# Adaptive-norm block with Fourier mixing, windowed attention and expert-choice MoE

A Trainium2 kernel in Tile, and a series of changes to it. Each change is traced through the code, then its result is given.

The kernel normalises the input with `ada` scale and shift, projects it, and runs a DFT mix by repeated halving on four channel groups and a windowed attention with sinks over eight blocks of 128 tokens. An output projection, a router softmax and sixteen experts of 128 tokens each follow, with expert results scatter-added into `out2`. Nearly every large matmul is done by `mm3`, which takes operands split into a high and a low part and sums three products in PSUM. Tiles come from pools whose tags share a fixed number of slots, and intermediate rows pass through DRAM tiles such as `md`, `hTd` and `h2d`. The scheduler orders engines by the recorded accesses to each tile, and a slot is handed on only after every access to its earlier tile.

## The inputs

The reference program's inputs, by name, type and shape:

~~~text
x: float32 [1, 1024, 1024]
c: float32 [1, 1024]
rel_bias: float32 [32, 8]
w_ada: float32 [1, 1024, 6144]
b_ada: float32 [1, 6144]
norm_mix_g: float32 [1, 1024]
norm_ffn_g: float32 [1, 1024]
w_in: float32 [1, 1024, 1280]
w_fourier: float32 [1, 8, 64, 64]
b_fourier: float32 [1, 8, 64]
q_norm_g: float32 [1, 64]
k_norm_g: float32 [1, 64]
sink: float32 [1, 8]
w_out: float32 [1, 1024, 1024]
w_router: float32 [1, 1024, 16]
w_gate: float32 [1, 16, 1024, 1024]
w_up: float32 [1, 16, 1024, 1024]
w_down: float32 [1, 16, 1024, 1024]
~~~

## The kernel

This version passes the check below.

~~~python
import math
from contextlib import ExitStack
import numpy as np
import concourse.bass as bass
import concourse.tile as tile
from concourse import mybir
from concourse._compat import with_exitstack
F32 = mybir.dt.float32
F32R = mybir.dt.float32r
BF = mybir.dt.bfloat16
I32 = mybir.dt.int32
AF = mybir.ActivationFunctionType
OP = mybir.AluOpType
AX = mybir.AxisListType
D = 1024
S = 1024
NT = 8
KC = 8
HD = 64
NH = 8
NE = 16
CAP = 128
EPS = 1e-6
NEG = -1.0e30
RAW1, RAW2, RAW3 = 3, 3, 4
@with_exitstack
def block_kernel(ctx: ExitStack, tc: tile.TileContext, t_in, out, dbg=None):
    nc = tc.nc
    PE, ACT, DVE, POOL, SP = nc.tensor, nc.scalar, nc.vector, nc.gpsimd, nc.sync
    def dump(name, ap):
        if dbg and name in dbg:
            SP.dma_start(dbg[name], ap)
    x = t_in["x"][0]
    w_ada, b_ada = t_in["w_ada"][0], t_in["b_ada"]
    w_in, w_out = t_in["w_in"][0], t_in["w_out"][0]
    w_gate, w_up, w_down = t_in["w_gate"][0], t_in["w_up"][0], t_in["w_down"][0]
    out2 = out[0]
    def pool(name, bufs=1, space=None, **kw):
        if space is None:
            return tc.tile_pool(name=name, bufs=bufs, reuse_waits="tile", **kw)
        return tc.tile_pool(name=name, bufs=bufs, space=space, **kw)
    cst = ctx.enter_context(pool("cst"))
    dram = ctx.enter_context(pool("dram", space=bass.MemoryType.DRAM))
    ps = ctx.enter_context(pool("ps", bufs=2, space=bass.MemoryType.PSUM))
    raw1 = ctx.enter_context(pool("raw1", bufs=RAW1))
    def pt(name="pt"):
        return ps.tile([128, 512], F32, name=name, tag="pt", bufs=2)
    def banks(stack, name, **tags):
        p = stack.enter_context(pool(name, space=bass.MemoryType.PSUM))
        return [lambda t=t, n=n: p.tile([128, 512], F32, name=t, tag=t, bufs=n) for t, n in tags.items()]
    def mm3(o, lh, ll, rh, rl, start, stop):
        PE.matmul(o, lh, rh, start=start, stop=False)
        PE.matmul(o, ll, rh, start=False, stop=False)
        PE.matmul(o, lh, rl, start=False, stop=stop)
    def split(hi, lo, src, eng=None):
        ACT.activation(hi, src, AF.Copy)
        (eng or DVE).tensor_tensor(lo, src, hi.bitcast(F32), op=OP.subtract)
    def raw(shape):
        return raw1.tile(shape, F32, name="raw", tag="raw")
    ident = cst.tile([128, 128], F32, name="ident")
    c_t = cst.tile([128, 8], F32, name="c_t")
    c_act = cst.tile([128, 8], F32, name="c_act")
    cols = cst.tile([128, 4, 8], F32, name="cols")
    ng1c, bscc, bshc, bfc = (cols[:, i, :] for i in range(4))
    ones = cst.tile([128, 128], F32, name="ones")
    mhalf = cst.tile([128, 16], F32, name="mhalf")
    G1c = cst.tile([128, 8], F32, name="G1c")
    sh1c = cst.tile([128, 8], F32, name="sh1c")
    g2_r = cst.tile([128, D], F32, name="g2_r")
    aff = cst.tile([128, NT, NE], F32, name="aff")
    SP.dma_start(c_t, t_in["c"].rearrange("b (p j) -> (b p) j", j=8))
    ACT.activation(c_act, c_t, AF.Silu)
    POOL.memset(ones, 1.0)
    POOL.memset(mhalf, -0.5)
    md = dram.tile([4, D], F32, name="md")
    hTd = dram.tile([NT, 128, 8, 128], F32, name="hTd")
    ydf = dram.tile([NT, 128, 4, 128], F32, name="ydf")
    yda = [dram.tile([128, 4, 128], F32, name=f"yda{t}") for t in range(NT)]
    h2d = dram.tile([S, D], F32, name="h2d")
    def mac(acc, u, n, j0):
        for j in range(n):
            w = c_act[:, j0 + j:j0 + j + 1]
            if j0 + j == 0:
                DVE.tensor_scalar(acc, u[:, j, :], w, None, op0=OP.mult)
            else:
                DVE.scalar_tensor_tensor(acc, u[:, j, :], w, acc, op0=OP.mult, op1=OP.add)
    def ada_row(pool_, part, cc, f):
        col = part * 1024 + cc * 512
        acc = pool_.tile([128, 512], F32, name="racc", bufs=1)
        for jh in range(2):
            u = raw([128, 4, 512])
            SP.dma_start(u, w_ada_v[:, jh * 4:jh * 4 + 4, col:col + 512])
            f(acc, u, 4, jh * 4)
        br = pool_.tile([1, 512], F32, name="br", bufs=1)
        SP.dma_start(br, b_ada[:, col:col + 512])
        p = pt()
        PE.matmul(p[0:1], ones[:, 0:1], acc, start=True, stop=True)
        DVE.tensor_tensor(br, p[0:1], br, op=OP.add)
        SP.dma_start(md[part - 2:part - 1, cc * 512:cc * 512 + 512], br)
    w_ada_v = w_ada.rearrange("(p j) c -> p j c", j=8)
    w_in_v = w_in.rearrange("(k p) c -> p k c", p=128)
    def rms(pool_, src, name):
        junk = pool_.tile([128, D], BF, name="junk", bufs=1)
        ss = pool_.tile([128, 1], F32, name=name + "s", bufs=3)
        ACT.activation(junk, src, AF.Square, accum_out=ss)
        DVE.tensor_scalar(ss, ss, 1.0 / D, EPS, op0=OP.mult, op1=OP.add)
        rs = pool_.tile([128, 1], F32, name=name + "r", bufs=3)
        POOL.tensor_tensor(rs, ss, mhalf[:, 0:1], op=OP.pow)
        return rs
    p_u = ExitStack()
    p_1 = ExitStack()
    ust = p_u.enter_context(pool("ust", side="right"))
    u_n = [ust.tile([128, 512], F32, name=f"un{t}") for t in range(4)]
    pa, = banks(p_u, "psA", pa=6)
    NA = 6
    p1 = p_1.enter_context(pool("p1"))
    xs = [None] * NT
    xs[6:] = [p1.tile([128, D], F32, name=f"xt{t}") for t in (6, 7)]
    wu_h = [p1.tile([128, 512], F32R, name=f"wuh{k}") for k in range(8)]
    wu_l = [p1.tile([128, 512], F32R, name=f"wul{k}") for k in range(8)]
    def load_x(t):
        SP.dma_start(xs[t], x[t * 128:(t + 1) * 128, :])
        rs = rms(p1, xs[t], "x")
        DVE.tensor_scalar(xs[t], xs[t], rs, None, op0=OP.mult)
    def norm_cols(kc, n, tp):
        hf = p1.tile([128, n, 128], F32, name=f"hf{n}", tag=f"hf{n}", bufs=2)
        hfv = hf.rearrange("p a b -> p (a b)")
        ACT.activation(hfv, tp[:, :n * 128], AF.Identity, scale=G1c[:, kc:kc + 1], bias=sh1c[:, kc:kc + 1])
        hi = p1.tile([128, n, 128], F32R, name=f"hh{n}", tag=f"hh{n}", bufs=2)
        lo = p1.tile([128, n, 128], F32R, name=f"hl{n}", tag=f"hl{n}", bufs=2)
        split(hi, lo, hf, POOL)
        return hf, hi, lo
    with ExitStack() as ph:
        p1x = ph.enter_context(pool("p1x"))
        xs[:6] = [p1x.tile([128, D], F32, name=f"xt{t}") for t in range(NA)]
        load_x(0)
        SP.dma_start(ident, t_in["k_ident"])
        SP.dma_start(ng1c, t_in["norm_mix_g"].rearrange("l (j p) -> p (l j)", p=128))
        SP.dma_start(bshc, b_ada[:, 0:1024].rearrange("l (j p) -> p (l j)", p=128))
        SP.dma_start(bscc, b_ada[:, 1024:2048].rearrange("l (j p) -> p (l j)", p=128))
        SP.dma_start(bfc[:, 0:4], t_in["b_fourier"].rearrange("l (j a) d -> (a d) (l j)", a=2))
        DVE.tensor_scalar(bscc, bscc, 1.0, None, op0=OP.add)
        acc_u = [pa() for _ in range(NA)]
        for kc in range(8):
            mc = []
            for part in (1, 0):
                u = p1x.tile([128, 8, 128], F32, name="mraw", tag="mraw", bufs=4)
                SP.dma_start(u, w_ada_v[:, :, part * 1024 + kc * 128:part * 1024 + kc * 128 + 128])
                acc = p1x.tile([128, 128], F32, name=f"macc{part}", bufs=2)
                mac(acc, u, 8, 0)
                mc.append(acc)
            r = raw([128, 512])
            SP.dma_start(r, w_in_v[:, kc, 0:512])
            split(wu_h[kc], wu_l[kc], r, POOL)
            if kc == 0:
                for t in range(1, NA):
                    load_x(t)
            mp = pt()
            for i in range(2):
                PE.matmul(mp[:, 2 * i:2 * i + 2], mc[i], ones[:, 0:2], start=True, stop=True)
            DVE.scalar_tensor_tensor(G1c[:, kc:kc + 1], mp[:, 0:1], bscc[:, kc:kc + 1], ng1c[:, kc:kc + 1],
                                     op0=OP.add, op1=OP.mult)
            DVE.tensor_tensor(sh1c[:, kc:kc + 1], mp[:, 2:3], bshc[:, kc:kc + 1], op=OP.add)
            tps = []
            for t0, n in ((0, 4), (4, 2)):
                tp = pt()
                for i in range(n):
                    PE.transpose(tp[:, i * 128:i * 128 + 128], xs[t0 + i][:, kc * 128:kc * 128 + 128], ident)
                tps.append((t0, n, tp))
            for t0, n, tp in tps:
                hf, hi, lo = norm_cols(kc, n, tp)
                SP.dma_start(hTd[t0:t0 + n, :, kc, :].rearrange("t p c -> p t c"), hf)
                for i in range(n):
                    mm3(acc_u[t0 + i], hi[:, i, :], lo[:, i, :], wu_h[kc], wu_l[kc], kc == 0, kc == 7)
        for t in (6, 7):
            load_x(t)
    pf = p_u.enter_context(pool("pf", side="right"))
    dh, dl = [], []
    for i, (rows, wid) in enumerate(((512, 512), (256, 256), (128, 128), (128, 128))):
        n = rows // 128
        r = raw([128, n, wid])
        SP.dma_start(r, t_in[f"k_dft{i}"].rearrange("(j p) c -> p j c", p=128))
        h = pf.tile([128, n, wid], F32R, name=f"dh{i}")
        l = pf.tile([128, n, wid], F32R, name=f"dl{i}")
        split(h, l, r)
        dh.append(h)
        dl.append(l)
    cs = pf.tile([128, 2, 128], F32, name="cs")
    SP.dma_start(cs, t_in["k_cs"].rearrange("a p c -> p a c"))
    wf = pf.tile([128, 4, 128], F32, name="wf")
    POOL.memset(wf, 0.0)
    for g in range(8):
        o = (g % 2) * 64
        SP.dma_start(wf[o:o + 64, g // 2, o:o + 64], t_in["w_fourier"][0, g])
    Af = pf.tile([128, 4, 128], F32, name="Af")
    ABh = pf.tile([128, 2, 4, 128], F32R, name="ABh")
    ABl = pf.tile([128, 2, 4, 128], F32R, name="ABl")
    for i in range(2):
        p = pa()
        for cc in range(4):
            PE.matmul(p[:, cc * 128:cc * 128 + 128], cs[:, i, :], wf[:, cc, :], start=True, stop=True)
        p = p.rearrange("p (a b) -> p a b", b=128)
        if i == 0:
            DVE.tensor_copy(Af, p)
        split(ABh[:, i], ABl[:, i], p)
    def hilo(name, a, b):
        r = pf.tile([128, 512], F32, name="fd", bufs=2)
        DVE.tensor_tensor(r, a, b, op=OP.subtract)
        h = pf.tile([128, 512], F32R, name=name + "h")
        l = pf.tile([128, 512], F32R, name=name + "l")
        split(h, l, r)
        return h, l
    def plus(name, a, b, eng):
        r = pf.tile([128, 512], F32, name=name, bufs=2 if name == "fd" else 1)
        eng.tensor_tensor(r, a, b, op=OP.add)
        return r
    st, u1, b1s = {}, {}, []
    def level1(j, acc):
        st[0, j] = hilo(f"f0{j}", u_n[j], acc)
        u1[j] = plus(f"u1{j}", u_n[j], acc, DVE)
    def mm_level1(j):
        h, l = st[0, j]
        for cc in range(4):
            mm3(b1s[cc], h[:, cc * 128:cc * 128 + 128], l[:, cc * 128:cc * 128 + 128], dh[0][:, j, :], dl[0][:, j, :],
                j == 0, j == 3)
    for j in (0, 1):
        ACT.activation(u_n[j], acc_u[j], AF.Copy)
        level1(j, acc_u[j + 4])
    for j in (2, 3):
        ACT.activation(u_n[j], acc_u[j], AF.Copy)
    acc2 = [pa(), pa()]
    b1s.extend(pa() for _ in range(4))
    for kc in range(8):
        tp = pt()
        for i in range(2):
            PE.transpose(tp[:, i * 128:i * 128 + 128], xs[6 + i][:, kc * 128:kc * 128 + 128], ident)
        hf, hi, lo = norm_cols(kc, 2, tp)
        SP.dma_start(hTd[6:8, :, kc, :].rearrange("t p c -> p t c"), hf)
        for i in range(2):
            mm3(acc2[i], hi[:, i, :], lo[:, i, :], wu_h[kc], wu_l[kc], kc == 0, kc == 7)
        if kc in (2, 5):
            mm_level1(kc // 3)
        if kc % 2 == 0:
            ada_row(p1, 2 + kc // 4, kc // 2 % 2, mac)
    for j in (2, 3):
        level1(j, acc2[j - 2])
    p_1.close()
    p_w = ExitStack()
    pw = p_w.enter_context(pool("pw"))
    wq_h = pw.tile([128, 8, 512], F32R, name="wqh")
    wq_l = pw.tile([128, 8, 512], F32R, name="wql")
    wk_h = pw.tile([128, 8, 256], F32R, name="wkh")
    wk_l = pw.tile([128, 8, 256], F32R, name="wkl")
    def load_qkv():
        for k0 in range(0, 8, 4):
            r = raw([128, 4, 512])
            SP.dma_start(r, w_in_v[:, k0:k0 + 4, 512:1024])
            split(wq_h[:, k0:k0 + 4], wq_l[:, k0:k0 + 4], r)
        r = raw([128, 8, 256])
        SP.dma_start(r, w_in_v[:, :, 1024:1280])
        split(wk_h, wk_l, r)
    for j in (2, 3):
        mm_level1(j)
    for j in range(2):
        st[1, j] = hilo(f"f1{j}", u1[j], u1[j + 2])
    u11 = [plus(f"u1b{j}", u1[j], u1[j + 2], POOL) for j in range(2)]
    st[2, 0] = hilo("f2", u11[0], u11[1])
    u111 = plus("fd", u11[0], u11[1], DVE)
    f3h = pf.tile([128, 512], F32R, name="f3h")
    f3l = pf.tile([128, 512], F32R, name="f3l")
    split(f3h, f3l, u111)
    st[3, 0] = f3h, f3l
    p512 = pf.tile([128, 4, 2], F32, name="p512")
    zero2 = pf.tile([128, 2], F32, name="zero2")
    POOL.memset(zero2, 0.0)
    pqs = {}
    def dft(cc):
        b1, b2 = b1s[cc], pa()
        for lev, bank, off, wid, n in ((1, b2, 0, 256, 2), (2, b2, 256, 128, 1), (3, b2, 384, 128, 1)):
            for j in range(n):
                h, l = st[lev, j]
                mm3(bank[:, off:off + wid], h[:, cc * 128:cc * 128 + 128], l[:, cc * 128:cc * 128 + 128],
                    dh[lev][:, j, :], dl[lev][:, j, :], j == 0, j == n - 1)
        ph_ = pf.tile([128, 2, 512], F32R, name="pqh", bufs=2)
        pl_ = pf.tile([128, 2, 512], F32R, name="pql", bufs=2)
        DVE.tensor_copy(p512[:, cc, :], b2[:, 448:449].to_broadcast([128, 2]))
        for o in (ph_, pl_):
            DVE.tensor_copy(o[:, 1, 448:450], zero2)
        for bank, off, dst, wid in ((b1, 0, 0, 256), (b2, 0, 256, 128), (b2, 256, 384, 64)):
            v = bank[:, off:off + 2 * wid].rearrange("p (a b) -> p a b", a=2)
            split(ph_[:, :, dst:dst + wid], pl_[:, :, dst:dst + wid], v)
        split(ph_[:, 0, 448:512], pl_[:, 0, 448:512], b2[:, 384:448])
        split(ph_[:, 1, 449:512], pl_[:, 1, 449:512], b2[:, 449:512])
        pqs[cc] = (ph_, pl_)
    def chan(cc):
        ph_, pl_ = pqs.pop(cc)
        qa, qb = pa(), pa()
        mm3(qa, ABh[:, 0, cc], ABl[:, 0, cc], ph_[:, 0], pl_[:, 0], True, True)
        mm3(qb, ABh[:, 1, cc], ABl[:, 1, cc], ph_[:, 1], pl_[:, 1], True, True)
        ya = pf.tile([128, 512], F32, name="ya", bufs=1)
        ACT.activation(ya, qa, AF.Identity, bias=bfc[:, cc:cc + 1])
        y = pf.tile([128, S], F32, name="yf", bufs=1)
        for off, n, k0, kstep in ((0, 256, 1, 2), (256, 128, 2, 4), (384, 64, 4, 8), (448, 64, 0, 8)):
            DVE.tensor_tensor(y[:, k0:k0 + (n - 1) * kstep + 1:kstep], ya[:, off:off + n], qb[:, off:off + n],
                              op=OP.subtract)
            if k0 == 0:
                off, n, k0 = off + 1, n - 1, 8
            DVE.tensor_tensor(y[:, S - k0:S - k0 - (n - 1) * kstep - 1:-kstep], ya[:, off:off + n],
                              qb[:, off:off + n], op=OP.add)
        p5 = pt()
        PE.matmul(p5[:, 0:2], Af[:, cc, :], p512[:, cc, :], start=True, stop=True)
        ACT.activation(y[:, 512:513], p5[:, 0:1], AF.Identity, bias=bfc[:, cc:cc + 1])
        SP.dma_start(ydf[:, :, cc, :].rearrange("t p c -> p t c"), y.rearrange("p (t c) -> p t c", c=128))
    for cc in range(5):
        if cc < 4:
            dft(cc)
        if cc == 1:
            load_qkv()
        if cc:
            chan(cc - 1)
    p_u.close()
    with ExitStack() as ph:
        at = ph.enter_context(pool("at", side="right"))
        pj, lgb, ypb = banks(ph, "psB", pj=2, lg=3, yp=1)
        qg = at.tile([128, 64], F32, name="qg")
        SP.dma_start(qg, t_in["q_norm_g"].to_broadcast([128, 64]))
        kg = at.tile([128, 64], F32, name="kg")
        SP.dma_start(kg, t_in["k_norm_g"].to_broadcast([128, 64]))
        gg = at.tile([128, 64], F32, name="gg")
        DVE.scalar_tensor_tensor(gg, qg, HD ** -0.5, kg, op0=OP.mult, op1=OP.mult)
        sink = at.tile([128, NH], F32, name="sink")
        SP.dma_start(sink, t_in["sink"].to_broadcast([128, NH]))
        rb = at.tile([32, 8], F32, name="rb")
        SP.dma_start(rb, t_in["rel_bias"])
        oh = at.tile([32, 512], F32, name="oh", tag="racc", bufs=1)
        SP.dma_start(oh, t_in["k_bucket"])
        brow = at.tile([8, 512], F32, name="brow")
        SP.dma_start(brow, t_in["k_band"].to_broadcast([8, 512]))
        p = pt()
        PE.matmul(p[:8], rb, oh, start=True, stop=True)
        DVE.tensor_tensor(brow, p[:8], brow, op=OP.add)
        bd = dram.tile([8, 512], F32, name="bd")
        SP.dma_start(bd, brow)
        bd2 = dram.tile([128, 8, 512], F32, name="bd2")
        SP.dma_start(bd2, bd[None, :, :].to_broadcast([128, 8, 512]))
        bias = at.tile([128, 8, 384], F32, name="bias")
        SP.dma_start(bias, bass.AP(tensor=bd2.tensor, offset=bd2.offset + 127,
                                   ap=[[8 * 512 - 1, 128], [512, 8], [1, 384]]))
        khi = at.tile([128, 2, S], F32R, name="khi")
        klo = at.tile([128, 2, S], F32R, name="klo")
        zero = at.tile([128, 3, 64], F32, name="zero")
        POOL.memset(zero, 0.0)
        fr, qks, qn = {}, {}, {}
        vring = [(at.tile([128, 320], F32R, name=f"vh{i}"), at.tile([128, 320], F32R, name=f"vl{i}")) for i in range(5)]
        for hl_ in vring:
            for o in hl_:
                POOL.tensor_copy(bass.AP(tensor=o.tensor, offset=o.offset, ap=[list(o.ap[0]), [128, 3], [1, 64]]),
                                 zero)
        vs = [vring[t % 5] for t in range(NT)]
        def proj(t):
            hf = at.tile([128, 8, 128], F32, name="hf", bufs=2)
            SP.dma_start(hf, hTd[t])
            hh, hl = [], []
            for b in range(2):
                hh.append(at.tile([128, 4, 128], F32R, name="hh", bufs=4))
                hl.append(at.tile([128, 4, 128], F32R, name="hl", bufs=4))
                split(hh[b], hl[b], hf[:, 4 * b:4 * b + 4])
            ak, aq = pj(), pj()
            for acc, wh, wl, wid in ((ak, wk_h, wk_l, 256), (aq, wq_h, wq_l, 512)):
                for kc in range(8):
                    mm3(acc[:, :wid], hh[kc // 4][:, kc % 4, :], hl[kc // 4][:, kc % 4, :], wh[:, kc, :],
                        wl[:, kc, :], kc == 0, kc == 7)
            h, l = vs[t]
            hv, lv = (o[:, 64:320].rearrange("p (a b) -> p a b", b=128)[:, :, 0:64] for o in (h, l))
            split(hv, lv, ak[:, 128:256].rearrange("p (a b) -> p a b", b=64))
            sq = at.tile([128, 640], F32, name="sq", bufs=1)
            ACT.activation(sq[:, 512:], ak[:, :128], AF.Square)
            ACT.activation(sq[:, :512], aq, AF.Square)
            qs = at.tile([128, 10], F32, name="qs", bufs=2)
            DVE.tensor_reduce(qs, sq.rearrange("p (h d) -> p h d", d=64), axis=AX.X, op=OP.add)
            DVE.tensor_scalar(qs, qs, 1.0 / HD, EPS, op0=OP.mult, op1=OP.add)
            qr = at.tile([128, 10], F32, name="qr", bufs=2)
            POOL.tensor_tensor(qr, qs, mhalf[:, :10], op=OP.pow)
            q_n = at.tile([128, 512], F32, name="qn", bufs=3)
            DVE.tensor_tensor(q_n.rearrange("p (h d) -> p h d", d=64), aq.rearrange("p (h d) -> p h d", d=64),
                              qr[:, :8, None].to_broadcast([128, 8, 64]), op=OP.mult)
            qn[t] = q_n
            kk = at.tile([128, 2, 64], F32, name="kk", bufs=1)
            DVE.tensor_tensor(kk, ak[:, :128].rearrange("p (h d) -> p h d", d=64),
                              qr[:, 8:10, None].to_broadcast([128, 2, 64]), op=OP.mult)
            kd = at.tile([128, 2, 2, 64], F32, name="kd", bufs=2)
            for dup in range(2):
                POOL.tensor_tensor(kd[:, :, dup, :], kk, gg[:, None, :].to_broadcast([128, 2, 64]), op=OP.mult)
            p = pt()
            for kv in range(2):
                PE.transpose(p[:, kv * 128:kv * 128 + 128], kd[:, kv].rearrange("p a d -> p (a d)"), ident)
            split(khi[:, :, t * 128:t * 128 + 128], klo[:, :, t * 128:t * 128 + 128],
                  p[:, :256].rearrange("p (a b) -> p a b", b=128))
        def span(t):
            return [b for b in (t - 1, t, t + 1) if 0 <= b < NT]
        def qprep(t, kv):
            pq = pt()
            for hp in range(2):
                PE.transpose(pq[:, hp * 128:hp * 128 + 128], qn[t][:, (kv * 2 + hp) * 128:(kv * 2 + hp + 1) * 128], ident)
            qk = at.tile([128, 2, 2, 128], F32R, name="qk", bufs=2)
            pqv = pq[:, :256].rearrange("p (a b) -> p a b", b=128)
            for par in range(2):
                hi_r = slice(par * 64, par * 64 + 64)
                lo_r = slice(64 - par * 64, 128 - par * 64)
                ACT.activation(qk[hi_r, :, par, :], pqv[hi_r], AF.Copy)
                DVE.tensor_tensor(qk[lo_r, :, par, :], pqv[hi_r], qk[hi_r, :, par, :].bitcast(F32), op=OP.subtract)
            qks[t, kv] = qk
        def front(t, kv):
            blocks = span(t)
            k0 = blocks[0] * 128
            wid = len(blocks) * 128
            j0 = k0 - (t - 1) * 128
            qk = qks.pop((t, kv))
            m = at.tile([128, 4], F32, name="m", bufs=4)
            negm = at.tile([128, 4], F32, name="negm", bufs=4)
            den = at.tile([128, 4], F32, name="den", bufs=4)
            es = at.tile([128, 4], F32, name="es", bufs=4)
            rin = at.tile([128, 4], F32, name="rin", bufs=4)
            sk = sink[:, kv * 4:kv * 4 + 4]
            sbs = []
            for i in range(4):
                lg = lgb()
                PE.matmul(lg[:, :wid], qk[:, i // 2, i % 2, :], khi[:, kv, k0:k0 + wid], start=True, stop=False)
                PE.matmul(lg[:, :wid], qk[:, i // 2, i % 2, :], klo[:, kv, k0:k0 + wid], start=False, stop=True)
                sb = at.tile([128, 384], F32, name="sb", bufs=16)
                DVE.tensor_tensor_reduce(sb[:, :wid], lg[:, :wid], bias[:, kv * 4 + i, j0:j0 + wid], 1.0,
                                         sk[:, i:i + 1], op0=OP.add, op1=OP.max, accum_out=m[:, i:i + 1])
                sbs.append(sb)
            DVE.tensor_scalar(negm, m, -1.0, None, op0=OP.mult)
            DVE.tensor_tensor(es, sk, m, op=OP.subtract)
            ACT.activation(es, es, AF.Exp)
            for i in range(4):
                ACT.activation(sbs[i][:, :wid], sbs[i][:, :wid], AF.Exp, bias=negm[:, i:i + 1],
                               accum_out=den[:, i:i + 1])
            DVE.tensor_tensor(den, den, es, op=OP.add)
            DVE.reciprocal(rin, den)
            for i in range(4):
                eng = DVE if i < 2 else POOL
                eng.tensor_scalar(sbs[i][:, :wid], sbs[i][:, :wid], rin[:, i:i + 1], None, op0=OP.mult)
            fr[t, kv] = sbs
        def back(t, kv):
            blocks = span(t)
            sbs = fr.pop((t, kv))
            yp = ypb()
            for bi, b in enumerate(blocks):
                pp = pt()
                for s_, i in enumerate((0, 2, 1, 3)):
                    PE.transpose(pp[:, s_ * 128:s_ * 128 + 128], sbs[i][:, bi * 128:bi * 128 + 128], ident)
                ph_ = at.tile([128, 512], F32R, name="pth", bufs=3)
                pl_ = at.tile([128, 512], F32R, name="ptl", bufs=3)
                split(ph_, pl_, pp)
                for par in range(2):
                    c0 = 64 + kv * 128 - par * 64
                    rs_ = slice(par * 256, par * 256 + 256)
                    mm3(yp[:, :256], vs[b][0][:, c0:c0 + 128], vs[b][1][:, c0:c0 + 128], ph_[:, rs_], pl_[:, rs_],
                        bi == 0 and par == 0, bi == len(blocks) - 1 and par == 1)
            ya = at.tile([128, 2, 128], F32, name="ya", bufs=2)
            ACT.activation(ya, yp[:, :256].rearrange("p (a b) -> p a b", b=128), AF.Copy)
            SP.dma_start(yda[t][:, kv * 2:kv * 2 + 2, :], ya)
        units = [(t, kv) for t in range(NT) for kv in range(2)]
        proj(0)
        proj(1)
        qprep(*units[0])
        for n in range(len(units) + 2):
            if n % 2 == 0 and n // 2 + 2 < NT:
                proj(n // 2 + 2)
                if n // 2 + 2 == NT - 1:
                    p_w.close()
            if n < len(units):
                front(*units[n])
            if n + 1 < len(units):
                qprep(*units[n + 1])
            if n >= 2:
                back(*units[n - 2])
            if n in (10, 13):
                ada_row(at, 4, n // 13, mac)
    raw3 = ctx.enter_context(pool("raw3", bufs=RAW3, side="right"))
    with ExitStack() as ph:
        po = ph.enter_context(pool("po"))
        p3 = ph.enter_context(pool("p3", side="right"))
        pa, = banks(ph, "psC", pa=6)
        wo_h = [po.tile([128, 2, D], F32R, name=f"woh{k}") for k in range(4)]
        wo_l = [po.tile([128, 2, D], F32R, name=f"wol{k}") for k in range(4)]
        for k in range(4):
            r = raw([128, 2, D])
            SP.dma_start(r, w_out.rearrange("(k p) c -> p k c", p=128)[:, 2 * k:2 * k + 2, :])
            split(wo_h[k], wo_l[k], r)
        g1_r, sh2_r, G2_r = (p3.tile([128, D], F32, name=n) for n in ("g1_r", "sh2_r", "G2_r"))
        for i, r in enumerate((g1_r, sh2_r, G2_r)):
            SP.dma_start(r, md[i:i + 1, :].to_broadcast([128, D]))
        ng2 = p3.tile([128, D], F32, name="ng2", tag="x2", bufs=2)
        SP.dma_start(ng2, t_in["norm_ffn_g"].to_broadcast([128, D]))
        DVE.scalar_tensor_tensor(G2_r, G2_r, 1.0, ng2, op0=OP.add, op1=OP.mult)
        wr = p3.tile([128, 8, NE], F32, name="wr")
        SP.dma_start(wr, t_in["w_router"][0].rearrange("(k p) e -> p k e", p=128))
        h2s = {}
        def oproj(t):
            rows = slice(t * 128, (t + 1) * 128)
            xt = p3.tile([128, D], F32, name="xt", bufs=2)
            SP.dma_start(xt, x[rows, :])
            yt = p3.tile([128, 8, 128], F32, name="yt", bufs=2)
            SP.dma_start(yt[:, 0:4], ydf[t])
            SP.dma_start(yt[:, 4:8], yda[t])
            yh = p3.tile([128, 8, 128], F32R, name="yh", bufs=2)
            yl = p3.tile([128, 8, 128], F32R, name="yl", bufs=2)
            split(yh, yl, yt)
            x2 = p3.tile([128, D], F32, name="x2", tag="x2", bufs=2)
            for hf in range(2):
                cs_ = slice(hf * 512, hf * 512 + 512)
                o = pa()
                for kc in range(8):
                    mm3(o, yh[:, kc, :], yl[:, kc, :], wo_h[kc // 2][:, kc % 2, cs_], wo_l[kc // 2][:, kc % 2, cs_],
                        kc == 0, kc == 7)
                DVE.tensor_tensor(x2[:, cs_], o, g1_r[:, cs_], op=OP.mult)
            DVE.tensor_tensor(x2, x2, xt, op=OP.add)
            SP.dma_start(out2[rows, :], x2)
            rs = rms(p3, x2, "o")
            h2 = p3.tile([128, D], F32, name="h2", bufs=2)
            DVE.scalar_tensor_tensor(h2, x2, rs, G2_r, op0=OP.mult, op1=OP.mult)
            POOL.tensor_tensor(h2, h2, sh2_r, op=OP.add)
            SP.dma_start(h2d[rows, :], h2)
            h2s[t] = h2
        def tail(t):
            h2 = h2s.pop(t)
            h2T = p3.tile([128, 8, 128], F32, name="h2T", bufs=2)
            for b in range(2):
                p = pt()
                for k in range(4):
                    PE.transpose(p[:, k * 128:k * 128 + 128], h2[:, (4 * b + k) * 128:(4 * b + k + 1) * 128], ident)
                ACT.activation(h2T[:, 4 * b:4 * b + 4].rearrange("p a b -> p (a b)"), p, AF.Copy)
            pl_ = pa()
            for kc in range(8):
                PE.matmul(pl_[:16, :128], wr[:, kc, :], h2T[:, kc, :], start=(kc == 0), stop=(kc == 7))
            lgT = p3.tile([16, 128], F32, name="lgT", bufs=2)
            ACT.activation(lgT, pl_[:16, :128], AF.Copy)
            pq = pt()
            PE.transpose(pq[:, :16], lgT, ident[:16, :16])
            mx = p3.tile([128, 1], F32, name="mx", bufs=2)
            DVE.tensor_reduce(mx, pq[:, :16], axis=AX.X, op=OP.max, negate=True)
            sm = p3.tile([128, 1], F32, name="sm", bufs=2)
            ex = p3.tile([128, 16], F32, name="ex", bufs=2)
            ACT.activation(ex, pq[:, :16], AF.Exp, bias=mx, accum_out=sm)
            rsm = p3.tile([128, 1], F32, name="rsm", bufs=2)
            DVE.reciprocal(rsm, sm)
            DVE.tensor_scalar(aff[:, t, :], ex, rsm, None, op0=OP.mult)
        for t in range(NT + 1):
            if t < NT:
                oproj(t)
            if t >= 1:
                tail(t - 1)
            if t in (1, 3):
                ada_row(p3, 5, t // 2, mac)
                if t == 3:
                    SP.dma_start(g2_r, md[3:4, :].to_broadcast([128, D]))
    dump("aff", aff)
    rt = ctx.enter_context(pool("rt"))
    pa, = banks(ctx, "psM", pa=6)
    tri = rt.tile([128, 128], BF, name="tri")
    tri_f = rt.tile([128, 2, 128], F32, name="tri_f")
    SP.dma_start(tri_f, t_in["k_tri"].rearrange("a p c -> p a c"))
    DVE.tensor_copy(tri, tri_f[:, 0, :])
    slots = tri_f[:, 1, :]
    ones_b = rt.tile([128, 128], BF, name="ones_b")
    POOL.memset(ones_b, 1.0)
    affT = rt.tile([128, 128], F32, name="affT")
    p = pt()
    PE.transpose(p[:, :128], aff.rearrange("p t e -> p (t e)"), ident)
    ACT.activation(affT, p[:, :128], AF.Copy)
    srt = rt.tile([128, 128], F32, name="srt")
    for r in range(16):
        DVE.max(srt[:, 8 * r:8 * r + 8], affT)
        if r < 15:
            DVE.match_replace(affT, srt[:, 8 * r:8 * r + 8], affT, -1.0)
    def bitonic(a, n, name):
        cur = a
        for st_ in (64, 32, 16, 8, 4, 2, 1):
            nx = rt.tile([n, 128], F32, name=name, tag=name, bufs=2)
            cv = cur.rearrange("p (g two s) -> p g two s", two=2, s=st_)
            nv = nx.rearrange("p (g two s) -> p g two s", two=2, s=st_)
            DVE.tensor_tensor(nv[:, :, 0, :], cv[:, :, 0, :], cv[:, :, 1, :], op=OP.max)
            DVE.tensor_tensor(nv[:, :, 1, :], cv[:, :, 0, :], cv[:, :, 1, :], op=OP.min)
            cur = nx
        return cur
    def merge(a, n, name):
        b = rt.tile([n, 128], F32, name=name + "b")
        DVE.tensor_copy(b, a[n:2 * n, ::-1])
        r = rt.tile([n, 128], F32, name=name + "m")
        DVE.tensor_tensor(r, a[:n, :], b, op=OP.max)
        return r
    s2 = bitonic(merge(srt, 64, "m1"), 64, "b1")
    s3 = bitonic(merge(s2, 32, "m2"), 32, "b2")
    p = pt()
    PE.matmul(p[:16, :128], ident[0:32, 16:32], s3, start=True, stop=True)
    mfin = rt.tile([16, 128], F32, name="mfin")
    DVE.tensor_tensor(mfin, s3[:16, :], p[:16, 127::-1], op=OP.max)
    thr = rt.tile([16, 1], F32, name="thr")
    DVE.tensor_reduce(thr, mfin, axis=AX.X, op=OP.min)
    dg = rt.tile([16, 16], F32, name="dg")
    DVE.tensor_scalar(dg, ident[:16, :16], thr, None, op0=OP.mult)
    p = pt()
    PE.matmul(p[:, :16], ones[:16, :], dg, start=True, stop=True)
    thb = rt.tile([128, NE], F32, name="thb")
    DVE.tensor_copy(thb, p[:, :16])
    ge = rt.tile([128, 16, NE], BF, name="ge")
    th_b = thb[:, None, :].to_broadcast([128, NT, NE])
    DVE.tensor_tensor(ge[:, 0:8, :], aff, th_b, op=OP.is_gt)
    DVE.tensor_tensor(ge[:, 8:16, :], aff, th_b, op=OP.is_equal)
    cum = [ge]
    for i, sh in enumerate((1, 2, 4, 8)):
        nx = rt.tile([128, 16, NE], BF, name=f"cum{i}")
        DVE.tensor_copy(nx[:, :sh, :], cum[-1][:, :sh, :])
        DVE.tensor_tensor(nx[:, sh:, :], cum[-1][:, sh:, :], cum[-1][:, :16 - sh, :], op=OP.add)
        cum.append(nx)
    p = pa()
    PE.matmul(p[:, :256], tri, ge.rearrange("p a e -> p (a e)"), start=True, stop=False)
    PE.matmul(p[:, 16:256], ones_b, cum[-1][:, :15, :].rearrange("p a e -> p (a e)"), start=False, stop=True)
    pos1 = rt.tile([128, 16, NE], F32, name="pos1")
    DVE.scalar_tensor_tensor(pos1.rearrange("p a e -> p (a e)"), p[:, :256], 1.0, ge.rearrange("p a e -> p (a e)"),
                             op0=OP.add, op1=OP.mult)
    pos = rt.tile([128, NT, NE], F32, name="pos")
    DVE.tensor_tensor(pos, pos1[:, 0:8, :], pos1[:, 8:16, :], op=OP.add)
    dump("pos", pos)
    aux = rt.tile([128, NT, NE, 6], BF, name="aux")
    SP_aux = rt.tile([128, NT, 2], F32, name="auxf")
    SP.dma_start(SP_aux, t_in["k_tok"])
    DVE.tensor_copy(aux[:, :, :, 0:2], SP_aux[:, :, None, :].to_broadcast([128, NT, NE, 2]))
    r1 = rt.tile([128, NT, NE], F32, name="r1")
    DVE.tensor_copy(aux[:, :, :, 2], aff)
    DVE.tensor_tensor(r1, aff, aux[:, :, :, 2], op=OP.subtract)
    DVE.tensor_copy(aux[:, :, :, 3], r1)
    DVE.tensor_tensor(r1, r1, aux[:, :, :, 3], op=OP.subtract)
    DVE.tensor_copy(aux[:, :, :, 4], r1)
    POOL.memset(aux[:, :, :, 5], 0.0)
    raw2 = ctx.enter_context(pool("raw2", bufs=RAW2))
    wk = ctx.enter_context(pool("wk"))
    n_unit = [0]
    def unit(src, k0, c0):
        n_unit[0] += 1
        i = n_unit[0] % (RAW1 + RAW2 + RAW3)
        rp = raw1 if i < RAW1 else raw3 if i < RAW1 + RAW3 else raw2
        r = rp.tile([128, 4, 512], F32, name="raw", tag="raw")
        SP.dma_start(r, src.rearrange("(k p) c -> p k c", p=128)[:, k0:k0 + 4, c0:c0 + 512])
        h = wk.tile([128, 4, 512], F32R, name="wh", bufs=4)
        l = wk.tile([128, 4, 512], F32R, name="wl", bufs=4)
        split(h, l, r)
        return h, l
    def gather(e):
        oneh = wk.tile([128, NT, 128], BF, name="oneh", bufs=2)
        for t in range(NT):
            DVE.tensor_scalar(oneh[:, t, :], slots, pos[:, t, e:e + 1], None, op0=OP.is_equal)
        p = pt()
        for t in range(NT):
            PE.matmul(p[:, :6], oneh[:, t, :], aux[:, t, e, :], start=(t == 0), stop=(t == NT - 1))
        ax = wk.tile([128, 6], F32, name="ax", bufs=2)
        DVE.tensor_copy(ax, p[:, :6])
        idx = wk.tile([128, 1], I32, name="idx", bufs=3)
        DVE.tensor_tensor(idx, ax[:, 0:1], ax[:, 1:2], op=OP.add)
        gt = wk.tile([128, 2], F32, name="gt", bufs=3)
        DVE.tensor_tensor(gt[:, 0:1], ax[:, 3:4], ax[:, 4:5], op=OP.add)
        DVE.tensor_tensor(gt[:, 1:2], gt[:, 0:1], ax[:, 2:3], op=OP.add)
        xe = wk.tile([128, D], F32, name="xe", bufs=2)
        POOL.indirect_dma_start(out=xe, out_offset=None, in_=h2d,
                                in_offset=bass.IndirectOffsetOnAxis(ap=idx[:, :1], axis=0))
        return idx, gt[:, 1:2], xe
    def flip(xe):
        xh = wk.tile([128, 8, 128], F32R, name="xh", bufs=2)
        xl = wk.tile([128, 8, 128], F32R, name="xl", bufs=2)
        for b in range(2):
            p = pt()
            for k in range(4):
                PE.transpose(p[:, k * 128:k * 128 + 128], xe[:, (4 * b + k) * 128:(4 * b + k + 1) * 128], ident)
            split(xh[:, 4 * b:4 * b + 4], xl[:, 4 * b:4 * b + 4], p.rearrange("p (a b) -> p a b", b=128))
        return xh, xl
    g = gather(0)
    xh, xl = flip(g[2])
    for e in range(NE):
        idx, gate, _ = g
        if e + 1 < NE:
            g = gather(e + 1)
        hh, hl = [], []
        for half in range(2):
            pab = []
            for w in (w_gate, w_up):
                o = pa()
                for kh in range(2):
                    wh, wl = unit(w[e], kh * 4, half * 512)
                    for k in range(4):
                        kc = kh * 4 + k
                        mm3(o, xh[:, kc, :], xl[:, kc, :], wh[:, k, :], wl[:, k, :], kc == 0, kc == 7)
                pab.append(o)
            hs = wk.tile([128, 512], F32, name="hs", bufs=1)
            ACT.activation(hs, pab[0], AF.Silu)
            DVE.tensor_tensor(hs, hs, pab[1], op=OP.mult)
            p = pt()
            for k in range(4):
                PE.transpose(p[:, k * 128:k * 128 + 128], hs[:, k * 128:(k + 1) * 128], ident)
            h = wk.tile([128, 4, 128], F32R, name="hh", bufs=2)
            l = wk.tile([128, 4, 128], F32R, name="hl", bufs=2)
            split(h, l, p.rearrange("p (a b) -> p a b", b=128))
            hh.append(h)
            hl.append(l)
        if e + 1 < NE:
            xh, xl = flip(g[2])
        ys = wk.tile([128, D], F32, name="ys", bufs=1)
        o = [pa(), pa()]
        for fh in range(2):
            for dh_ in range(2):
                wh, wl = unit(w_down[e], fh * 4, dh_ * 512)
                for k in range(4):
                    mm3(o[dh_], hh[fh][:, k, :], hl[fh][:, k, :], wh[:, k, :], wl[:, k, :],
                        fh == 0 and k == 0, fh == 1 and k == 3)
        for dh_ in range(2):
            DVE.scalar_tensor_tensor(ys[:, dh_ * 512:dh_ * 512 + 512], o[dh_], gate,
                                     g2_r[:, dh_ * 512:dh_ * 512 + 512], op0=OP.mult, op1=OP.mult)
        POOL.indirect_dma_start(out=out2, out_offset=bass.IndirectOffsetOnAxis(ap=idx[:, :1], axis=0),
                                in_=ys, in_offset=None, compute_op=OP.add)
def _bucket(rel):
    n = np.abs(rel)
    nf = np.maximum(n, 1).astype(np.float32)
    large = 8 + (np.log(nf / np.float32(8)) / np.float32(math.log(16.0)) * np.float32(8)).astype(np.int32)
    large = np.minimum(large, 15)
    return np.where(rel > 0, 16, 0) + np.where(n < 8, n, large)
def constants():
    k = {"k_ident": np.eye(128, dtype=np.float32)}
    s = np.arange(1024, dtype=np.float64)
    def dft(rows, ks):
        ang = (s[:rows, None] * np.asarray(ks)[None, :]) % 1024 * (2 * np.pi / 1024)
        return np.concatenate([np.cos(ang), np.sin(ang)], axis=1)
    m = np.arange(256)
    d = [dft(512, 2 * m + 1), dft(256, 4 * m[:128] + 2), dft(128, 8 * m[:64] + 4), dft(128, 8 * m[:64])]
    d[3][:, 64] = np.cos(np.pi * s[:128])
    for i, a in enumerate(d):
        k[f"k_dft{i}"] = a.astype(np.float32)
    ch = np.outer(np.arange(64), np.arange(64)) % 64 * (2 * np.pi / 64)
    cs = np.zeros((2, 128, 128))
    for i, f in enumerate((np.cos(ch), np.sin(ch))):
        cs[i, :64, :64] = f / 256
        cs[i, 64:, 64:] = f / 256
    k["k_cs"] = cs.astype(np.float32)
    rel = np.arange(512) - 127 - 128
    oh = np.zeros((32, 512), np.float32)
    band = np.full((1, 512), NEG, np.float32)
    ok = np.abs(rel) <= 128
    oh[_bucket(rel)[ok], np.arange(512)[ok]] = 1.0
    band[0, ok] = 0.0
    k["k_bucket"], k["k_band"] = oh, band
    p = np.arange(128)
    k["k_tri"] = np.stack([(p[:, None] < p[None, :]).astype(np.float32),
                           np.broadcast_to(p + 1.0, (128, 128)).astype(np.float32)])
    tok = np.zeros((128, 8, 2), np.float32)
    tok[:, :, 0] = np.arange(8) * 128
    tok[:, :, 1] = p[:, None]
    k["k_tok"] = tok
    return k
_INS = ["x", "c", "rel_bias", "w_ada", "b_ada", "norm_mix_g", "norm_ffn_g", "w_in", "w_fourier", "b_fourier",
        "q_norm_g", "k_norm_g", "sink", "w_out", "w_router", "w_gate", "w_up", "w_down"]
def kernel(**inputs):
    import concourse.bacc as bacc
    from concourse.bass_utils import run_bass_kernel_spmd
    nc = bacc.Bacc("TRN2", target_bir_lowering=False, num_devices=1)
    arrays, t_in = {}, {}
    for name, a in [(n, inputs[n]) for n in _INS] + list(constants().items()):
        a = np.ascontiguousarray(a)
        arrays[f"in_{name}_dram"] = a
        t_in[name] = nc.dram_tensor(f"in_{name}_dram", a.shape, mybir.dt.from_np(a.dtype), kind="ExternalInput").ap()
    out = nc.dram_tensor("out_0_dram", (1, S, D), F32, kind="ExternalOutput").ap()
    with tile.TileContext(nc) as tc:
        block_kernel(tc, t_in, out)
    r = run_bass_kernel_spmd(nc, [arrays], core_ids=[0])
    return r.results[0]["out_0_dram"]
~~~

## The check

Each version is built for the chip and then run in the instruction-level simulator with its race detector on. The run must end, and the outputs must be finite and agree with the reference within bounds. A version can fail by a data race (a PSUM bank conflict among them), a semaphore race, a deadlock, NaN or inf, wrong values, a read of memory that it has not written, or a refusal by the build. The simulator fills memory that was never written with NaN and refuses most reads of bytes that still belong to an earlier tile. Tile gives a tile its slot at its first write; tiles of one tag take their slots in the order in which the code first writes them, while other ready work may be reordered; a deadlock over slots is found when the kernel is built.

## Change 1, to the kernel above

~~~diff
--- before.py
+++ after.py
@@ -84,6 +84,15 @@
                 DVE.tensor_scalar(acc, u[:, j, :], w, None, op0=OP.mult)
             else:
                 DVE.scalar_tensor_tensor(acc, u[:, j, :], w, acc, op0=OP.mult, op1=OP.add)
+    def mac_side(acc, u, n, j0):
+        for j in range(n):
+            ACT.activation(u[:, j, :], u[:, j, :], AF.Copy, scale=c_act[:, j0 + j:j0 + j + 1])
+        POOL.tensor_tensor(u[:, 0:2, :], u[:, 0:2, :], u[:, 2:4, :], op=OP.add)
+        if j0 == 0:
+            POOL.tensor_tensor(acc, u[:, 0, :], u[:, 1, :], op=OP.add)
+        else:
+            POOL.tensor_tensor(u[:, 0, :], u[:, 0, :], u[:, 1, :], op=OP.add)
+            POOL.tensor_tensor(acc, acc, u[:, 0, :], op=OP.add)
     def ada_row(pool_, part, cc, f):
         col = part * 1024 + cc * 512
         acc = pool_.tile([128, 512], F32, name="racc", bufs=1)
@@ -240,8 +249,8 @@
             mm3(acc2[i], hi[:, i, :], lo[:, i, :], wu_h[kc], wu_l[kc], kc == 0, kc == 7)
         if kc in (2, 5):
             mm_level1(kc // 3)
-        if kc % 2 == 0:
-            ada_row(p1, 2 + kc // 4, kc // 2 % 2, mac)
+        if kc in (0, 4):
+            ada_row(p1, 2, kc // 4, mac)
     for j in (2, 3):
         level1(j, acc2[j - 2])
     p_1.close()
@@ -370,9 +379,6 @@
                 for kc in range(8):
                     mm3(acc[:, :wid], hh[kc // 4][:, kc % 4, :], hl[kc // 4][:, kc % 4, :], wh[:, kc, :],
                         wl[:, kc, :], kc == 0, kc == 7)
-            h, l = vs[t]
-            hv, lv = (o[:, 64:320].rearrange("p (a b) -> p a b", b=128)[:, :, 0:64] for o in (h, l))
-            split(hv, lv, ak[:, 128:256].rearrange("p (a b) -> p a b", b=64))
             sq = at.tile([128, 640], F32, name="sq", bufs=1)
             ACT.activation(sq[:, 512:], ak[:, :128], AF.Square)
             ACT.activation(sq[:, :512], aq, AF.Square)
@@ -391,6 +397,9 @@
             kd = at.tile([128, 2, 2, 64], F32, name="kd", bufs=2)
             for dup in range(2):
                 POOL.tensor_tensor(kd[:, :, dup, :], kk, gg[:, None, :].to_broadcast([128, 2, 64]), op=OP.mult)
+            h, l = vs[t]
+            hv, lv = (o[:, 64:320].rearrange("p (a b) -> p a b", b=128)[:, :, 0:64] for o in (h, l))
+            split(hv, lv, ak[:, 128:256].rearrange("p (a b) -> p a b", b=64))
             p = pt()
             for kv in range(2):
                 PE.transpose(p[:, kv * 128:kv * 128 + 128], kd[:, kv].rearrange("p a d -> p (a d)"), ident)
@@ -477,8 +486,8 @@
                 qprep(*units[n + 1])
             if n >= 2:
                 back(*units[n - 2])
-            if n in (10, 13):
-                ada_row(at, 4, n // 13, mac)
+            if n % 3 == 1 and n < 12:
+                ada_row(at, 3 + n // 6, n // 3 % 2, mac_side)
     raw3 = ctx.enter_context(pool("raw3", bufs=RAW3, side="right"))
     with ExitStack() as ph:
         po = ph.enter_context(pool("po"))
~~~

The change adds `mac_side`, which forms the `ada_row` sums on ACT and POOL, runs parts 3 and 4 with it in the attention loop, and places the V `split` in `proj` after `kd`. Two things are to be checked: whether the `mac_side` calls fill both halves of `md` rows 1 and 2 with the sums `mac` gives, and whether `ak` still holds V when the `split` fills `vs[t]`.

`ada_row` loads two `u` tiles of four weight rows and calls `f(acc, u, 4, jh * 4)`, so `j0` is 0, then 4. ACT scales each `u[:, j, :]` in place by `c_act[:, j0 + j:j0 + j + 1]`, and POOL adds rows 2 and 3 onto rows 0 and 1. At `j0 == 0` the sum of those two rows creates `acc`; at 4 the same sum is added to it. All eight products enter once, as in `mac`. The condition admits n = 1, 4, 7 and 10, giving part and half (3, 0), (3, 1), (4, 0), (4, 1). Rows 1 and 2 of `md` are complete, and kc 0 and 4 write both halves of row 0.

`ak` and `aq` take the two slots of tag `pj`. After the last `mm3`, `ak` is only read, by the Square and by `kk`, before the `split`. The next `proj` gets that slot only after every access, the `split` included. Columns 128:256 therefore still hold V, and they fill columns 64:128 and 192:256 of `vs[t]` before `back` reads them.

Verdict: it passes the check.

Result: the version passed the check.

## Change 2, on top of change 1

~~~diff
--- before.py
+++ after.py
@@ -220,7 +220,7 @@
         split(h, l, r)
         return h, l
     def plus(name, a, b, eng):
-        r = pf.tile([128, 512], F32, name=name, bufs=2 if name == "fd" else 1)
+        r = pf.tile([128, 512], F32, name=name)
         eng.tensor_tensor(r, a, b, op=OP.add)
         return r
     st, u1, b1s = {}, {}, []
@@ -249,8 +249,8 @@
             mm3(acc2[i], hi[:, i, :], lo[:, i, :], wu_h[kc], wu_l[kc], kc == 0, kc == 7)
         if kc in (2, 5):
             mm_level1(kc // 3)
-        if kc in (0, 4):
-            ada_row(p1, 2, kc // 4, mac)
+        if kc % 2 == 0:
+            ada_row(p1, 2 + kc // 4, kc // 2 % 2, mac)
     for j in (2, 3):
         level1(j, acc2[j - 2])
     p_1.close()
@@ -397,9 +397,6 @@
             kd = at.tile([128, 2, 2, 64], F32, name="kd", bufs=2)
             for dup in range(2):
                 POOL.tensor_tensor(kd[:, :, dup, :], kk, gg[:, None, :].to_broadcast([128, 2, 64]), op=OP.mult)
-            h, l = vs[t]
-            hv, lv = (o[:, 64:320].rearrange("p (a b) -> p a b", b=128)[:, :, 0:64] for o in (h, l))
-            split(hv, lv, ak[:, 128:256].rearrange("p (a b) -> p a b", b=64))
             p = pt()
             for kv in range(2):
                 PE.transpose(p[:, kv * 128:kv * 128 + 128], kd[:, kv].rearrange("p a d -> p (a d)"), ident)
@@ -486,8 +483,8 @@
                 qprep(*units[n + 1])
             if n >= 2:
                 back(*units[n - 2])
-            if n % 3 == 1 and n < 12:
-                ada_row(at, 3 + n // 6, n // 3 % 2, mac_side)
+            if n in (10, 13):
+                ada_row(at, 4, n // 13, mac)
     raw3 = ctx.enter_context(pool("raw3", bufs=RAW3, side="right"))
     with ExitStack() as ph:
         po = ph.enter_context(pool("po"))
~~~

The change restores the earlier `ada_row` schedule with `mac`, drops the `bufs` argument in `plus`, and removes the V `split` lines after `kd` in `proj`. Two things are to be checked: whether every column of the `vring` tiles that `back` reads has been written, and whether tag `fd` keeps a consistent slot count with a free slot for `u111` when `hilo` and `plus` both request it.

Each `vring` tile has 320 columns. The `POOL.tensor_copy` of `zero` writes three runs of 64 at step 128: 0:64, 128:192 and 256:320. In the version it starts from, the `split` after `kd` writes 64:128 and 192:256, and the diff removes it. `back` still reads `c0:c0 + 128` with `c0` of 64, 0, 192 and 128, which covers all 320 columns. The two V runs would be read without having been written, a real fault, but one that lies later in the code.

`hilo` requests `name="fd", bufs=2`, first through `level1` at j = 0. `plus` now requests `r = pf.tile([128, 512], F32, name=name)`, which takes the default of `pool("pf", side="right")`, namely one slot. A tile without a tag uses its name as tag, so `u111 = plus("fd", u11[0], u11[1], DVE)` asks for `fd` with one slot after seven requests with two. Tiles of one tag share one set of slots, so the two counts contradict each other. The build stops at this request, before `proj` is called.

Verdict: the build refuses it.

Result: the version was refused by the build.

~~~text
AssertionError: In a pool, same tags must have the same bufs, align_bytes and offset, but bufs 1 != 2 or align_bytes 32 != 32 or offset None != None for fd
  line 779, in kernel: block_kernel(tc, t_in, out)
  line 277, in block_kernel: u111 = plus("fd", u11[0], u11[1], DVE)
  line 223, in plus: r = pf.tile([128, 512], F32, name=name)
~~~

## Change 3, on top of change 1

~~~diff
--- before.py
+++ after.py
@@ -274,7 +274,7 @@
         st[1, j] = hilo(f"f1{j}", u1[j], u1[j + 2])
     u11 = [plus(f"u1b{j}", u1[j], u1[j + 2], POOL) for j in range(2)]
     st[2, 0] = hilo("f2", u11[0], u11[1])
-    u111 = plus("fd", u11[0], u11[1], DVE)
+    u111 = plus("u111", u11[0], u11[1], DVE)
     f3h = pf.tile([128, 512], F32R, name="f3h")
     f3l = pf.tile([128, 512], F32R, name="f3l")
     split(f3h, f3l, u111)
~~~

The change gives the `u111` sum its own tile name, `u111`, in place of the `fd` tag it shared with `hilo`. Two things are to be checked: whether `pf` with one more 2 KiB tag fits in SBUF beside `cst`, `raw1`, `ust` and `p1`, and whether the name `u111` is distinct from every other tag in `pf`, those of `u1` and `u11` included.

`pf` reserves all its tags from its opening, also those first written after `p_1.close()`. Per partition, `dh` and `dl` take 22 KiB; `cs`, `wf`, `Af`, `ABh` and `ABl` 13; two `fd` slots 4; seven `hilo` pairs 28; the `u1` and `u1b` tiles 12; `f3h` and `f3l` 4; `pqh` and `pql` 16; `ya` and `yf` 6. `p512` and `zero2` take 32 B each after padding. With 2 KiB for `u111`, the sum is 107 KiB and 64 B.

Beside it, `cst` holds 5,952 B, `raw1` 24 KiB and `ust` 8 KiB. `p1` holds 64 KiB and 192 B: `xt` 8, `wuh` and `wul` 32, `norm_cols` 18, `junk` 2, `racc` and `br` 4, and six padded statistics. Together that is 102 KiB. The Trainium skill's page "SBUF — State Buffer" gives about 208 KiB usable, so about 106 KiB remain, less than `pf` needs.

The other `plus` names are `u10` to `u13`, `u1b0` and `u1b1`. `u111` is distinct, so it shares no slot, and `pf` cannot be placed.

Verdict: the build refuses it.

Result: the version was refused by the build.

~~~text
ValueError: Not enough space for pool "pf" with 107.0625 kb per partition, max_allocated=0 in MemoryType.SB. There was 105.84375 kb per partition left
  Pool allocated at kernel.py:186
  line 782, in kernel: block_kernel(tc, t_in, out)
~~~

## Change 4, to the kernel above

~~~diff
--- before.py
+++ after.py
@@ -240,8 +240,8 @@
             mm3(acc2[i], hi[:, i, :], lo[:, i, :], wu_h[kc], wu_l[kc], kc == 0, kc == 7)
         if kc in (2, 5):
             mm_level1(kc // 3)
-        if kc % 2 == 0:
-            ada_row(p1, 2 + kc // 4, kc // 2 % 2, mac)
+        if kc in (0, 4):
+            ada_row(p1, 2, kc // 4, mac)
     for j in (2, 3):
         level1(j, acc2[j - 2])
     p_1.close()
~~~

The change makes the `kc` loop call `ada_row` only at 0 and 4, both times for part 2. Two things are to be checked: whether every row of `md` that is loaded into `g1_r`, `sh2_r` and `G2_r` is written by some remaining `ada_row` call, and whether the calls at 0 and 4 cover both 512-column halves of row 0.

`ada_row` writes `md[part - 2:part - 1, cc * 512:cc * 512 + 512]`, so part 2 fills row 0, part 3 row 1, part 4 row 2 and part 5 row 3. After the diff the calls are: kc 0 and 4 with part 2, n 10 and 13 in the attention loop with part 4, and t 1 and 3 in the output loop with part 5. The rows written are 0, 2 and 3. The loads read `md[i:i + 1, :]` for i = 0, 1, 2 into `g1_r`, `sh2_r` and `G2_r`. Row 1 is thus loaded into `sh2_r` with all 1024 of its columns unwritten.

`md` is a DRAM tile that the simulator has filled with NaN, and `to_broadcast([128, D])` reads that row for all 128 partitions. Every element of this read is NaN, and `POOL.tensor_tensor(h2, h2, sh2_r, op=OP.add)` would carry it into every `h2`.

For row 0, `kc // 4` is 0 at kc 0 and 1 at kc 4, so columns 0:512 and 512:1024 are both written. That half of the change holds; the load of row 1 reads NaN.

Verdict: it produces NaN or inf.

Result: the version produced NaN or inf.

~~~text
NonfiniteError: md_80 has 131072 nan elements, 100%
~~~

## Change 5, to the kernel above

~~~diff
--- before.py
+++ after.py
@@ -211,7 +211,7 @@
         split(h, l, r)
         return h, l
     def plus(name, a, b, eng):
-        r = pf.tile([128, 512], F32, name=name, bufs=2 if name == "fd" else 1)
+        r = pf.tile([128, 512], F32, name=name)
         eng.tensor_tensor(r, a, b, op=OP.add)
         return r
     st, u1, b1s = {}, {}, []
~~~

The change drops the `bufs` argument in `plus`, so its tiles, the one named `fd` included, take the default of `pf`. Two things are to be checked: whether tag `fd` can be requested with `bufs=2` in `hilo` and with the default in `plus`, and whether `u111` gets an `fd` slot whose earlier tile has had its last read.

`hilo` requests its difference tile as `r = pf.tile([128, 512], F32, name="fd", bufs=2)`. It is called for `f00` to `f03`, `f10`, `f11` and `f2`, seven times, before the `u111` line. `plus` now requests `r = pf.tile([128, 512], F32, name=name)`. With no `bufs`, this takes the count of the pool, and `pool("pf", side="right")` leaves `bufs=1`. For `u10` to `u13`, `u1b0` and `u1b1` that equals the old value of 1. For `u111 = plus("fd", u11[0], u11[1], DVE)` it does not: the tag, which defaults to the name, is already set up with two slots and is now asked for with one. A tag has one set of slots, so the request contradicts the earlier seven and the build refuses it there.

As for reuse, on two slots the eighth `fd` tile would follow the sixth, that of `f11`. That tile's last reads are the ACT copy and DVE subtract of `split`, which stand earlier in the code. Reuse would hold, but the request itself is rejected before any slot is assigned.

Verdict: the build refuses it.

Result: the version was refused by the build.

~~~text
AssertionError: In a pool, same tags must have the same bufs, align_bytes and offset, but bufs 1 != 2 or align_bytes 32 != 32 or offset None != None for fd
  line 773, in kernel: block_kernel(tc, t_in, out)
  line 268, in block_kernel: u111 = plus("fd", u11[0], u11[1], DVE)
  line 214, in plus: r = pf.tile([128, 512], F32, name=name)
~~~

## Change 6, to the kernel above

~~~diff
--- before.py
+++ after.py
@@ -265,7 +265,7 @@
         st[1, j] = hilo(f"f1{j}", u1[j], u1[j + 2])
     u11 = [plus(f"u1b{j}", u1[j], u1[j + 2], POOL) for j in range(2)]
     st[2, 0] = hilo("f2", u11[0], u11[1])
-    u111 = plus("fd", u11[0], u11[1], DVE)
+    u111 = plus("u111", u11[0], u11[1], DVE)
     f3h = pf.tile([128, 512], F32R, name="f3h")
     f3l = pf.tile([128, 512], F32R, name="f3l")
     split(f3h, f3l, u111)
~~~

The change names the tile of the `u111` sum `u111` instead of `fd`, so it no longer shares slots with the tiles of `hilo`. Two things are to be checked: whether the SBUF left while `pf` and `p1` are both open holds the added 2 KiB tag, and whether no other tile in `pf` carries the tag `u111`.

While `pf` opens, four SBUF pools stand beside it. Per partition `cst` holds 5,952 B, mostly `g2_r` at 4 KiB; `raw1` holds three slots of 8 KiB; `ust` holds four tiles of 2 KiB; `p1` holds 64 KiB and 192 B. Their sum is 102 KiB. The Trainium skill's page "SBUF — State Buffer" gives about 208 KiB usable on each partition, so about 106 KiB remain.

`pf` has 22 KiB for the DFT tables, 13 for `cs`, `wf`, `Af`, `ABh` and `ABl`, 4 for two `fd` slots, 28 for seven `hilo` pairs, 12 for the six `u1` and `u1b` tiles, 4 for `f3h` and `f3l`, 16 for `pqh` and `pql`, 6 for `ya` and `yf`, and 64 B for `p512` and `zero2`. That is 105 KiB and 64 B, which fits. The new 2 KiB tag brings it to 107 KiB and 64 B, which does not.

The tag is new: the other `plus` names are `u10` to `u13`, `u1b0`, `u1b1`. So nothing is shared, and the pool finds no room although `u111` is first written after `p_1.close()`.

Verdict: the build refuses it.

Result: the version was refused by the build.

~~~text
ValueError: Not enough space for pool "pf" with 107.0625 kb per partition, max_allocated=0 in MemoryType.SB. There was 105.84375 kb per partition left
  Pool allocated at kernel.py:177
  line 773, in kernel: block_kernel(tc, t_in, out)
~~~

## Change 7, on top of change 1

~~~diff
--- before.py
+++ after.py
@@ -220,7 +220,7 @@
         split(h, l, r)
         return h, l
     def plus(name, a, b, eng):
-        r = pf.tile([128, 512], F32, name=name, bufs=2 if name == "fd" else 1)
+        r = pf.tile([128, 512], F32, name=name)
         eng.tensor_tensor(r, a, b, op=OP.add)
         return r
     st, u1, b1s = {}, {}, []
@@ -272,9 +272,9 @@
         mm_level1(j)
     for j in range(2):
         st[1, j] = hilo(f"f1{j}", u1[j], u1[j + 2])
-    u11 = [plus(f"u1b{j}", u1[j], u1[j + 2], POOL) for j in range(2)]
+    u11 = [plus(f"u11{j}", u1[j], u1[j + 2], POOL) for j in range(2)]
     st[2, 0] = hilo("f2", u11[0], u11[1])
-    u111 = plus("fd", u11[0], u11[1], DVE)
+    u111 = plus("u111", u11[0], u11[1], DVE)
     f3h = pf.tile([128, 512], F32R, name="f3h")
     f3l = pf.tile([128, 512], F32R, name="f3l")
     split(f3h, f3l, u111)
@@ -379,6 +379,9 @@
                 for kc in range(8):
                     mm3(acc[:, :wid], hh[kc // 4][:, kc % 4, :], hl[kc // 4][:, kc % 4, :], wh[:, kc, :],
                         wl[:, kc, :], kc == 0, kc == 7)
+            h, l = vs[t]
+            hv, lv = (o[:, 64:320].rearrange("p (a b) -> p a b", b=128)[:, :, 0:64] for o in (h, l))
+            split(hv, lv, ak[:, 128:256].rearrange("p (a b) -> p a b", b=64))
             sq = at.tile([128, 640], F32, name="sq", bufs=1)
             ACT.activation(sq[:, 512:], ak[:, :128], AF.Square)
             ACT.activation(sq[:, :512], aq, AF.Square)
~~~

The change drops `bufs` in `plus`, renames the `u11` tiles to `u11{j}` and the `fd` sum to `u111`, and adds a V `split` before `sq` in `proj`. Two things are to be checked: whether the `u111` sum can get its slot while its input `u11[1]` is still to be read, and whether two V `split` calls per `proj` leave `vs[t]` right for `back`.

`u11 = [plus(f"u11{j}", u1[j], u1[j + 2], POOL) for j in range(2)]` names its tiles `u110` and `u111`, and `u111 = plus("u111", u11[0], u11[1], DVE)` asks for `u111` again. A tile's tag defaults to its name, and `plus` now leaves the `pf` default of one slot. POOL writes `u11[1]` and takes that slot. The sum needs it at its first write, the DVE add. The slot is freed after the last access to `u11[1]`, and that access is the same add, which reads it as `b`. The add waits for the slot, and the slot waits for the add.

Without the add, `f3h` and `f3l` are not written, so level 3 of `dft` and then `chan(0)` stall. `dft(0)` and `dft(1)` hold both slots of `pqh` and `pql`, and `dft(2)` waits for a third.

The two V `split` calls read the same `ak[:, 128:256]` and write the same `hv` and `lv`, with only reads of `ak` between them. The second repeats the values of the first, so `vs[t]` is unaffected; the circle on `u111` decides.

Verdict: it deadlocks.

Result: the version deadlocked.

~~~text
DeadlockException: Deadlock detected!
Tile pqh_1233 (needed by I-1236, InstTensorCopy from kernel.py::297) is waiting for a slot of tag 'pqh' (without tag= or offset=, a tile's tag is its name) of pool 'pf' (bufs=2); all of that tag's slots are held by pqh_1142, pqh_1170.
Tile pql_1234 (needed by I-1237, InstTensorCopy from kernel.py::297) is waiting for a slot of tag 'pql' (without tag= or offset=, a tile's tag is its name) of pool 'pf' (bufs=2); all of that tag's slots are held by pql_1143, pql_1171.
Tile u111_1120 (needed by I-1121, InstTensorTensor from kernel.py::224) is waiting for a slot of tag 'u111' (without tag= or offset=, a tile's tag is its name) of pool 'pf' (bufs=1); all of that tag's slots are held by u111_1112.
[cut]
~~~
